# Two-layer trunk with three gated attention branches and adaptive normalization

A Trainium2 kernel in Tile, and a series of changes to it. Each change is traced through the code, then its result is given.

Each of two layers projects a normalized hidden state into three attention branches (`fox`, `sb`, `dsa`), gates and merges them, and adds the projected result to the residual. Most matmuls use a high and a low `F32R` part of each operand, which ScalarE and VectorE make with `hi` and `lo`; TensorE accumulates them in PSUM tiles of tags `g`, `t` and `a`. The code is emitted by cooperating generators: a main sequence yields inside its matmul loops, and spawned threads resume once `self.now`, advanced by `mm` and `tp`, has passed their delay or a condition such as `has` holds. That emission order fixes which write a read depends on, and also the order in which tiles of one tag are first written. SBUF and PSUM tiles share a fixed number of slots per tag, and a slot passes on when its tile's last access is done.

## The inputs

The reference program's inputs, by name, type and shape:

~~~text
x: float32 [1, 512, 1024]
c: float32 [1, 1024]
positions: int32 [1, 512]
w_ada: float32 [2, 1024, 3072]
b_ada: float32 [2, 3072]
g_norm: float32 [2, 1024]
w_in: float32 [2, 1024, 8912]
b_fgt: float32 [2, 8]
g_kv: float32 [2, 128]
w_kv_up: float32 [2, 128, 128]
w_br_fox: float32 [2, 512, 1024]
w_br_dsa: float32 [2, 512, 1024]
w_br_sb: float32 [2, 512, 1024]
w_out: float32 [2, 1024, 1024]
g_final: float32 [1024]
~~~

## The kernel

This version passes the check below. Parts that the changes do not touch are left out, as marked.

~~~python
from contextlib import ExitStack
from collections import deque
from itertools import chain
import numpy as np
import concourse.bass as bass
import concourse.tile as tile
from concourse import mybir
from concourse.masks import make_identity
from concourse._compat import with_exitstack
F32 = mybir.dt.float32
F32R = mybir.dt.float32r
I32 = mybir.dt.int32
AF = mybir.ActivationFunctionType
ALU = mybir.AluOpType
P = 128
D = 1024
S = 512
KC = D // P
NB = S // P
NH = 8
HD = 64
DEPTH = 2
EPS = 1e-6
BIG = 1.0e30
SENT = -2.0e38
NEG = -3.0e38
O_FQ, O_FK, O_FV, O_FF, O_FG = 0, 512, 1024, 1536, 1544
O_DQ, O_DCKV, O_DIQ, O_DIK, O_DG = 2056, 2568, 2696, 3208, 3280
O_SQ, O_SK, O_SV, O_SG, O_MERGE = 3792, 4304, 4816, 5328, 5840
NSM = 208
class Trunk:
    def __init__(self, ctx, tc, args):
# ... lines 33 to 35 left out
        self.sb = ctx.enter_context(tc.tile_pool(name="sb", bufs=1))
        self.pp = ctx.enter_context(tc.tile_pool(name="pp", bufs=1, space=bass.MemoryType.PSUM))
        self.dr = ctx.enter_context(tc.tile_pool(name="dr", bufs=1, space=bass.MemoryType.DRAM))
# ... lines 39 to 43 left out
    def t(self, shape, dt, tag, bufs=1):
        self.n += 1
        return self.sb.tile(shape, dt, tag=tag, name=f"{tag}_{self.n}", bufs=bufs)
    def ps(self, tag, shape=(P, 512)):
        self.n += 1
        bufs = {"g": 3, "t": 4, "a": 1}[tag]
        return self.pp.tile(list(shape), F32, tag="p" + tag, name=f"p{tag}_{self.n}", bufs=bufs)
    def mm(self, o, s, m, first, last):
        self.now += int(np.prod(m.shape[1:])) / 2400.0
        self.nc.tensor.matmul(o, s, m, start=first, stop=last, skip_group_check=True)
    def tp(self, o, i, n=P):
        self.now += 0.109
        self.nc.tensor.transpose(o, i, self.ident[:n, :n])
    def mark(self, key, us=0.0):
        self.ready[key] = self.now + us
    def has(self, *key):
        return lambda: self.ready.get(key, 1e9) <= self.now
    def spawn(self, gen, us=0.0):
        self.threads.append([self.now + us, gen])
    def poll(self):
# ... lines 64 to 71 left out
    def bank(self, us):
        if min(self.tfree) > self.now:
            yield lambda: min(self.tfree) <= self.now
        self.tfree[self.tfree.index(min(self.tfree))] = self.now + us
# ... lines 76 to 90 left out
    def pin(self, ins):
        self.tc.keep_in_program_order(ins)
    def hi(self, out, in_, scale=1.0):
        self.nc.scalar.activation(out, in_, AF.Copy, scale=scale)
    def lo(self, out, in_, hi, scale=None):
        if scale is None:
            self.nc.vector.tensor_tensor(out, in_, hi.bitcast(F32), ALU.subtract)
        else:
            self.nc.vector.scalar_tensor_tensor(out, in_, scale, hi.bitcast(F32), ALU.mult, ALU.subtract)
    def load(self, src, kc):
        raw = self.t([P, 1024], F32, "raw", 3)
        n = src.shape[1]
        v = raw[:, : kc * n].rearrange("p (k n) -> p k n", k=kc)
        self.nc.sync.dma_start(v, src.rearrange("(k p) n -> p k n", p=P))
        return v
    def split(self, v):
        _, a, b = v.shape
        wh = self.t([P, 1024], F32R, "wh", 4)[:, : a * b].rearrange("p (k n) -> p k n", k=a)
        wl = self.t([P, 1024], F32R, "wl", 4)[:, : a * b].rearrange("p (k n) -> p k n", k=a)
        self.hi(wh, v)
        self.lo(wl, v, wh)
        return wh, wl
    def mm3(self, ps, sh, sl, mh, ml, first, last):
        self.mm(ps, sh, mh, first, False)
        self.mm(ps, sh, ml, False, False)
        self.mm(ps, sl, mh, False, last)
    def gemm_a(self, ps, w, x, ks=range(KC), ts=slice(0, S)):
        wh, wl = w
        xh, xl = x
        for k in ks:
            self.mm3(ps[:, ts], wh[:, k, :], wl[:, k, :], xh[k][:, ts], xl[k][:, ts], k == 0, k == KC - 1)
            yield
    def gemm_b(self, ps, ws, n, tbs, ks=range(KC)):
        for i, tb in enumerate(tbs):
            sl = slice(tb * P, tb * P + P)
            o = ps[:, i * n:(i + 1) * n]
            for k in ks:
                wh, wl = ws[k // 4]
                hh, hl = self.hH[:, k, sl], self.hL[:, k, sl]
                self.mm(o, hh, wh[:, k % 4, :], k == 0 and i == 0, False)
                self.mm(o, hh, wl[:, k % 4, :], False, False)
                self.mm(o, hl, wh[:, k % 4, :], False, k == KC - 1)
                yield
    def win(self, l, col, n):
        return self.a["w_in"][l, :, col:col + n]
    def a_unit(self, l, col):
        return self.split(self.load(self.win(l, col, P), KC))
    def b_unit(self, l, col):
        return [self.split(self.load(self.a["w_in"][l, j * 512:(j + 1) * 512, col:col + 256], 4)) for j in range(2)]
    def a_gemm(self, l, col, post):
        w = self.a_unit(l, col)
        ps = self.ps("g")
        yield from self.gemm_a(ps, w, self.h())
        post(ps)
    def b_gemm(self, l, col, tbs, post, tag="g"):
        ws = self.b_unit(l, col)
        for i in range(0, len(tbs), 2):
            ps = self.ps("g" if i else tag)
            yield from self.gemm_b(ps, ws, 256, tbs[i:i + 2])
            post(i // 2, ps)
# ... lines 151 to 161 left out
    def forget_bias(self):
        self.bf = []
        for l in range(DEPTH):
            b = self.t([NH, 1], F32, f"bf{l}")
            self.nc.sync.dma_start(b, self.a["b_fgt"][l, :].unsqueeze(1))
            self.bf.append(b)
# ... lines 168 to 187 left out
    def params(self):
        self.tp(self.prm_ps[:, 8:80], self.raw_prm, 72)
        self.nc.vector.tensor_copy(self.prm[:, 8:80], self.prm_ps[:, 8:80])
    def load_positions(self):
        self.pi = self.t([P, NB, 2], I32, "pi")
        self.nc.sync.dma_start(self.pi, self.a["positions"][0].bitcast(I32).rearrange("(b p t) -> p b t", p=P, t=2))
    def rope_tables(self):
        nc = self.nc
        pf = self.t([P, NB], F32, "pf")
        nc.vector.tensor_copy(pf, self.pi[:, :, 0])
        half = HD // 2
        freq = np.float32(10000.0) ** (-(np.arange(half, dtype=np.float32) / np.float32(half)))
        fr = self.t([P, half], F32, "fr")
        for j in range(half):
            nc.gpsimd.memset(fr[:, j:j + 1], float(freq[j]))
        self.C = self.t([P, NB, HD], F32, "ropeC")
        self.Sg = self.t([P, NB, HD], F32, "ropeS")
        sh = [P, NB, half]
        ang = self.t([P, S], F32, "rq", 2)[:, :NB * half].rearrange("p (n f) -> p n f", n=NB)
        nc.vector.tensor_tensor(ang, pf.unsqueeze(2).to_broadcast(sh), fr.unsqueeze(1).to_broadcast(sh), ALU.mult)
        two_pi = 2.0 * np.pi
        c1 = 6.28125
        c2 = float(np.float32(np.floor((two_pi - c1) * 2.0 ** 21) / 2.0 ** 21))
        c3 = float(two_pi - c1 - c2)
        magic = 12582912.0
        pim = float(np.nextafter(np.float32(np.pi), np.float32(0)))
        for quarter, dst, neg in ((0.25, self.C, 0), (0.0, self.Sg, 1)):
            k = self.t(sh, F32, "rt1")
            r = self.t(sh, F32, "rt2")
            nc.vector.tensor_scalar(k, ang, 1.0 / two_pi, quarter, ALU.mult, ALU.add)
            nc.vector.tensor_scalar(k, k, magic, magic, ALU.add, ALU.subtract)
            nc.vector.scalar_tensor_tensor(r, k, -c1, ang, ALU.mult, ALU.add)
            nc.vector.scalar_tensor_tensor(r, k, -c2, r, ALU.mult, ALU.add)
            nc.vector.scalar_tensor_tensor(r, k, -c3, r, ALU.mult, ALU.add)
            nc.vector.tensor_scalar(r, r, float(quarter * two_pi), pim, ALU.add, ALU.min)
            nc.vector.tensor_scalar(r, r, -pim, None, ALU.max)
            nc.scalar.activation(dst[:, :, half:], r, AF.Sin)
            nc.vector.tensor_scalar(dst[:, :, :half], dst[:, :, half:], -1.0 if neg else 1.0, None, ALU.mult)
    def ada_sum(self, acc, v, j, k, k0=0):
        nc = self.nc
        if k == k0:
            nc.vector.tensor_scalar(acc, v[:, j, :], self.sc[:, k:k + 1], None, ALU.mult)
        else:
            nc.vector.scalar_tensor_tensor(acc, v[:, j, :], self.sc[:, k:k + 1], acc, ALU.mult, ALU.add)
# ... lines 232 to 245 left out
    def ada(self, l, part, out, gap):
        out[part] = m = self.t([P, 8], F32, f"mod{part}", 2)
        for b in range(4):
            acc = self.t([P, 256], F32, "ada")
            for q in range(2):
                src = self.a["w_ada"][l, q * 512:(q + 1) * 512, part * D + b * 256:part * D + b * 256 + 256]
                v = self.load(src, 4)
                for j in range(4):
                    self.ada_sum(acc, v, j, 4 * q + j)
                yield gap
            yield from self.bank(1.0)
            self.ada_end(l, part, b, 256, acc, m, "t")
        self.mark(("ada", l, part), 2.0)
    def rstd(self, out, ssq, n):
        nc = self.nc
        nc.vector.tensor_scalar(out, ssq, 1.0 / n, EPS, ALU.mult, ALU.add)
        nc.gpsimd.tensor_tensor(out, out, self.mhalf[:, :out.shape[1]], ALU.pow)
    def load_x(self):
        xt = []
        for j in range(2):
            v = self.t([P, 2, D], F32, "vs", 2)
            self.nc.sync.dma_start(v, self.a["x"][0, j * 256:(j + 1) * 256, :].rearrange("(t p) d -> p t d", p=P))
            xt.append(v)
        return xt
    def spill(self, xc, k0):
        for k, v in enumerate(xc):
            self.nc.sync.dma_start(self.xd[k0 + k], v)
            yield 3.0
    def rows(self, r, tag, tbs):
        rb = self.ps(tag)
        for i, tb in enumerate(tbs):
            self.tp(rb[:, i * P:(i + 1) * P], r[:, tb:tb + 1].to_broadcast([P, P]))
        return rb
    def h(self):
        return [[x[:, k, :] for k in range(KC)] for x in (self.hH, self.hL)]
    def new_h(self):
        self.hH = self.t([P, KC, S], F32R, "hH")
        self.hL = self.t([P, KC, S], F32R, "hL")
    def scale_h(self, xc, rb, gs, shift, k, ts):
        n = ts.stop - ts.start
        t = self.t([P, S], F32, "tm", 2)[:, :n]
        self.nc.vector.scalar_tensor_tensor(t, xc[k][:, ts], gs[:, k:k + 1], rb[:, :n], ALU.mult, ALU.mult)
        self.nc.scalar.activation(self.hH[:, k, ts], t, AF.Identity, bias=shift[:, k:k + 1])
        return t
    def rest_h(self, t, shift, k, ts):
        self.nc.vector.scalar_tensor_tensor(self.hL[:, k, ts], t, shift[:, k:k + 1], self.hH[:, k, ts].bitcast(F32),
                                            ALU.add, ALU.subtract)
    def make_h(self, xc, rb, gs, shift, ks, ts):
        for k in ks:
            self.rest_h(self.scale_h(xc, rb, gs, shift, k, ts), shift, k, ts)
    def rope(self, outs, x, cb, sb):
        nc = self.nc
        _, n, _ = x.shape
        sw = lambda v: v.rearrange("p n (t f) -> p n t f", t=2)
        t1 = self.t([P, n, HD], F32, "rt1")
        t2 = self.t([P, n, HD], F32, "rt2")
        nc.vector.tensor_tensor(t1, x, cb, ALU.mult)
        nc.vector.tensor_tensor(sw(t2), sw(x)[:, :, ::-1, :], sw(sb), ALU.mult)
        for o in outs:
            nc.vector.tensor_tensor(o, t1, t2, ALU.add)
    def stack_q(self, qs, srcs, scale):
        half = (slice(0, 64), slice(64, 128))
        for i, (q, s) in enumerate(zip(qs, srcs)):
            a = half[i % 2]
            self.hi(q[a, :], s[a, :], scale)
        for i, (q, s) in enumerate(zip(qs, srcs)):
            a, b = half[i % 2], half[1 - i % 2]
            self.lo(q[b, :], s[a, :], q[a, :], scale)
    def stack_k(self, src, tags=(("kh", 5), ("kl", 5))):
        pt = self.ps("t")
        for tb in range(NB):
            self.tp(pt[:, tb * P:(tb + 1) * P], src[:, tb, :])
        kh, kl = [self.t([P, S], F32R, *x) for x in tags]
        self.hi(kh, pt)
        self.lo(kl, pt, kh)
        return kh, kl
    def small_raw(self, l, j):
        raw = self.t([P, 4, NSM], F32, "raw", 3)
        for dst, col, n in ((0, O_DCKV, 128), (128, O_DIK, 72), (200, O_FF, 8)):
            self.nc.sync.dma_start(raw[:, :, dst:dst + n],
                                   self.a["w_in"][l, j * 512:(j + 1) * 512, col:col + n].rearrange("(k p) n -> p k n", p=P))
        return raw
    def small_load(self, l, j):
        return self.split(self.small_raw(l, j))
    def small_take(self, sms, ps):
        sms.append(self.t([P, 2, NSM], F32, "tm", 2))
        self.nc.scalar.copy(sms[-1], ps[:, :2 * NSM].rearrange("p (t n) -> p t n", t=2))
    def small_post(self, l, sms):
# ... lines 334 to 340 left out
        gkv = self.t([P, 256], F32, "ada")[:, :P]
        nc.sync.dma_start(gkv, self.a["g_kv"][l:l + 1, :].to_broadcast([P, P]))
        sm = [sms[tb // 2][:, tb % 2, :] for tb in range(NB)]
        ssq = self.t([P, NB], F32, "ssq", 2)
        for tb in range(NB):
            junk = self.t([P, P], F32, "rt1")
            self.pin(nc.scalar.activation(junk, sm[tb][:, 0:P], AF.Square, accum_out=ssq[:, tb:tb + 1]))
        r = self.t([P, NB], F32, "rstd", 2)
        self.rstd(r, ssq, P)
        kn = self.t([P, NB, P], F32, "tmp", 2)
        for tb in range(NB):
            nc.vector.scalar_tensor_tensor(kn[:, tb, :], sm[tb][:, 0:P], r[:, tb:tb + 1], gkv, ALU.mult, ALU.mult)
        ik = self.t([P, NB, P], F32, "tmp", 2)
        for u in range(2):
            v = ik[:, 2 * u:2 * u + 2, :]
            self.rope([v[:, :, 0:64], v[:, :, 64:128]], sms[u][:, :, 128:192],
                      self.C[:, 2 * u:2 * u + 2, :], self.Sg[:, 2 * u:2 * u + 2, :])
        iw = self.t([P, NB, NH], F32, "iw")
        for u in range(2):
            nc.vector.tensor_scalar(iw[:, 2 * u:2 * u + 2, :], sms[u][:, :, 192:200], float(NH ** -0.5), float(HD ** -0.5),
                                    ALU.mult, ALU.mult)
        self.iw = iw
        yield 8.0
        pt = self.ps("t")
        for tb in range(NB):
            self.tp(pt[:, tb * P:(tb + 1) * P], kn[:, tb, :])
        nh = self.t([P, S], F32R, "y", 8)
        nl = self.t([P, S], F32R, "y", 8)
        self.hi(nh, pt)
        self.lo(nl, pt, nh)
        pt = self.ps("t")
        for tb in range(NB):
            self.tp(pt[:NH, tb * P:(tb + 1) * P], sm[tb][:, 200:208])
        z = self.t([NH, S], F32, "fm", 2)
        w = self.t([NH, S], F32, "fm", 2)
        self.pin(nc.scalar.activation(z, pt[:NH, :], AF.Identity, bias=self.bf[l]))
        nc.scalar.activation(w, z, AF.Abs)
        nc.scalar.activation(w, w, AF.Sigmoid)
        nc.scalar.activation(w, w, AF.Ln)
        nc.vector.scalar_tensor_tensor(z, z, 0.0, w, ALU.min, ALU.add)
        nc.vector.tensor_tensor_scan(w, z, z, 0.0, ALU.add, ALU.bypass)
        self.frow = []
        for j in range(2):
            fr = self.t([P, S], F32, "mix", 8)
            nc.scalar.dma_start(fr[0:P:32, :], w[4 * j:4 * j + 4, :])
            self.frow.append(fr)
        yield 3.0
        self.ik = self.stack_k(ik, (("y", 8), ("y", 8)))
        self.mark(("ik", l), 8.0)
        ps = self.ps("a")
        for tb in range(NB):
            s = slice(tb * P, tb * P + P)
            for i, (x, y) in enumerate(((nh, wh), (nh, wl), (nl, wh))):
                self.mm(ps[:, s], x[:, s], y, i == 0, i == 2)
        kv = ps.rearrange("p (t c) -> p t c", t=NB)
        dv = self.t([P, NB, 192], F32R, "dvs")
        self.hi(dv[:, :, 0:64], kv[:, :, 64:128])
        self.hi(dv[:, :, 128:192], kv[:, :, 64:128])
        self.lo(dv[:, :, 64:128], kv[:, :, 64:128], dv[:, :, 0:64])
        self.dv = dv
        dk = self.t([P, NB, P], F32, "tmp", 2)
        self.rope([dk[:, :, 0:64], dk[:, :, 64:128]], kv[:, :, 0:64], self.C, self.Sg)
        yield 25.0
        yield from self.bank(3.0)
        self.dk = self.stack_k(dk)
    def turn_tables(self):
        self.CT, self.ST = [self.t([P, S], F32, n) for n in ("ropeCT", "ropeST")]
        for src, dst in zip(self.both, (self.CT, self.ST)):
            pt = self.ps("t")
            for tb in range(NB):
                self.tp(pt[:, tb * P:(tb + 1) * P], src[:, tb, :, :].rearrange("p a d -> p (a d)"))
            self.nc.vector.tensor_copy(dst, pt)
    def rope_pair(self, ps, ts, scale, qs):
        nc = self.nc
        n = ts.stop - ts.start
        ps = ps[:, ts]
        t1 = self.t([P, S], F32, "rq", 2)[:, :n]
        t2 = self.t([P, S], F32, "rq", 2)[:, :n]
        for j in range(4):
            nc.scalar.copy(t2[32 * j:32 * j + 32, :], ps[32 * (j ^ 1):32 * (j ^ 1) + 32, :])
        nc.vector.tensor_tensor(t1, ps, self.CT[:, ts], ALU.mult)
        nc.vector.tensor_tensor(t2, t2, self.ST[:, ts], ALU.mult)
        nc.vector.tensor_tensor(t1, t1, t2, ALU.add)
        q = [self.t([P, S], F32R, "qst", 6)[:, :n] for _ in range(2)]
        self.stack_q(q, (t1, t1), scale)
        qs += q
    def rope_q(self, l, col, ts, scale, qs, key, tag="g"):
        for j in range(2):
            w = self.a_unit(l, col + j * P)
            ps = self.ps("g" if j else tag)
            yield from self.gemm_a(ps, w, self.h(), range(KC), ts)
            self.rope_pair(ps, ts, scale, qs)
        self.mark(key, 8.0)
    def indexer(self, l, iqs):
        nc = self.nc
        self.score = [None] + [self.t([P, (b + 1) * P], F32, f"score{b}") for b in range(1, NB)]
        yield self.has("ik", l)
        kh, kl = self.ik
        for h in range(NH):
            if h % 4 == 0:
                yield self.has("iq", l, h // 4)
            q = iqs[h // 4][h % 4]
            for b in range(1, NB):
                n = (b + 1) * P
                yield from self.bank(T_HOLD)
                ps = self.ps("t")
                st = q[:, (b - 1) * P:b * P]
                self.mm(ps[:, :n], st, kh[:, :n], True, False)
                self.mm(ps[:, :n], st, kl[:, :n], False, True)
                r = self.t([P, 512], F32, "tmp", 2)
                nc.scalar.activation(r[:, :n], ps[:, :n], AF.Relu)
                s = self.score[b]
# ... lines 453 to 457 left out
                yield IDX_GAP
            self.mark(("ix", l, h))
        for b in range(1, NB):
            d = self.score[b][:, b * P:(b + 1) * P]
# ... lines 462 to 504 left out
    def sb_block(self, b, q, kh, kl):
# ... lines 506 to 520 left out
        return s
    def head(self, l, kind, h, prev, y, block, vst, done):
        pr = []
        for b in range(NB):
            if b == 1 and prev:
                yield self.has("t", *prev)
            yield from self.bank(T_HOLD)
            pr.append(block(b))
            yield QK_GAP
        self.mark(("qk", l, kind, h))
        yield SM_GAP if kind == "sb" else SM_GAP + 1.2
        yield lambda: not self.av_busy
        self.av_busy = True
        av = self.ps("a")
        th, tl = {}, {}
        for kb in range(NB + 1):
            if kb < NB:
# ... lines 538 to 540 left out
                for qb in range(kb, NB):
                    self.tp(pt[:, (qb - kb) * P:(qb - kb + 1) * P], pr[qb][:, kb * P:(kb + 1) * P])
                th[kb] = self.t([P, 512], F32R, "pt", 4)
                tl[kb] = self.t([P, 512], F32R, "pt", 4)
                self.hi(th[kb][:, :n], pt[:, :n])
                self.lo(tl[kb][:, :n], pt[:, :n], th[kb][:, :n])
                if kb == 1:
                    self.mark(("t", l, kind, h))
            if kb:
                k = kb - 1
# ... lines 551 to 557 left out
        if h % 2:
            self.spawn(done())
    def gate_tile(self, ps):
        nc = self.nc
        th = self.t([P, S], F32, "tmp", 2)
        nc.scalar.activation(th, ps, AF.Tanh, scale=0.5)
        g = self.t([P, S], F32, "gt", 2)
        nc.vector.scalar_tensor_tensor(g, th, 1.0, ps, ALU.add, ALU.mult)
        return g
    def take_av(self, y, o, av):
        nc = self.nc
        a = slice(64 * o, 64 * o + 64)
        b = slice(64 - 64 * o, 128 - 64 * o)
        nc.scalar.copy(y[a, :], av[b, :])
        nc.vector.tensor_tensor(y[a, :], y[a, :], av[a, :], ALU.add)
    def finish_pair(self, l, kind, p, gs, y, ys, wait):
        nc = self.nc
        yield lambda: p in gs
        g = gs[p]
        nc.vector.tensor_tensor(y, y, g, ALU.mult)
        if wait:
            yield wait
        yh = self.t([P, S], F32R, "y", 8)
        yl = self.t([P, S], F32R, "y", 8)
        self.hi(yh, y)
        self.lo(yl, y, yh)
        ys[p] = (yh, yl)
        self.mark((kind, l, "y", p), 4.0)
    def values(self, l, col, u, out, key):
        nc = self.nc
        out[u] = vs = self.t([P, NB, 4 * P], F32R, "vs", 2)
        def post(i, ps):
            pv = ps.rearrange("p (a b d) -> p a b d", a=4, b=2)
            dst = vs[:, 2 * i:2 * i + 2, :].rearrange("p t (a b d) -> p (t a) b d", a=2, b=4)
            self.hi(dst[:, :, 0::3, :], pv)
            self.lo(dst[:, :, 1:3, :], pv, dst[:, :, 0::3, :])
            if i:
                self.mark(key, 3.0)
        yield from self.b_gemm(l, col + u * 256, range(NB), post)
    def pair_q(self, ps, scale, q):
        q += [self.t([P, S], F32R, "qst", 6) for _ in range(2)]
        self.stack_q(q, (ps, ps), scale)
    def pair_k(self, ps, k):
        half = (slice(0, 64), slice(64, 128))
        for o in range(2):
            kh = self.t([P, S], F32R, "kh", 5)
            kl = self.t([P, S], F32R, "kl", 5)
            self.nc.gpsimd.memset(kl[half[1 - o], :].bitcast(F32), 0.0)
            k.append((kh, kl))
        for (kh, _), a in zip(k, half):
            self.hi(kh[a, :], ps[a, :])
        for (kh, kl), a in zip(k, half):
            self.lo(kl[a, :], ps[a, :], kh[a, :])
        for (kh, _), a, b in zip(k, half, half[::-1]):
            self.hi(kh[b, :], kh[a, :].bitcast(F32))
    def pair(self, l, kind, cols, p, scale, st):
        q, k = st[p] = ([], [])
        yield from self.a_gemm(l, cols[0] + p * P, lambda ps: self.pair_q(ps, scale, q))
        yield from self.a_gemm(l, cols[1] + p * P, lambda ps: self.pair_k(ps, k))
        self.mark((kind, l, "pair", p), 5.0)
    def silu(self, l, col, p, gs):
        def post(ps):
            gs[p] = self.gate_tile(ps)
        yield from self.a_gemm(l, col + p * P, post)
    def gate(self, l, b, m, th):
        yield from self.a_gemm(l, O_MERGE + b * D + m * P,
                               lambda ps: self.nc.scalar.activation(th, ps, AF.Tanh, scale=0.5))
    def merge(self, l, b, m, wname, ys, th, wb):
        nc = self.nc
        if m % 2 == 0:
            wb[:] = self.split(self.load(self.a[wname][l, :, m * P:m * P + 256], 4))
        py = self.ps("g")
        wh, wl = wb
        c = slice((m % 2) * P, (m % 2) * P + P)
        for k in range(4):
            self.mm3(py, wh[:, k, c], wl[:, k, c], ys[k][0], ys[k][1], k == 0, k == 3)
            yield
        nc.vector.scalar_tensor_tensor(th, th, 1.0, py, ALU.add, ALU.mult)
        if b:
            nc.vector.tensor_tensor(self.mix[m], self.mix[m], th, ALU.add)
    def project(self, l, gate, out, st):
        nc = self.nc
        last = l + 1 == DEPTH
        mH, mL = [], []
        for m in range(KC):
            mH.append(self.t([P, S], F32R, *(("kh", 5) if m < 5 else ("kl", 5))))
            mL.append(self.t([P, S], F32R, *(("qst", 6) if m < 6 else ("pt", 4))))
            self.hi(mH[m], self.mix[m])
            self.lo(mL[m], self.mix[m], mH[m])
        xc = st["xc"] = []
        acc = self.t([P, S], F32, "fm", 2)
        r = st["r"] = self.t([P, NB], F32, "rstd", 2)
        rows = [self.t([P, 2, D], F32, "vs", 2) for _ in range(2)] if last else None
        wu, pss, xrs = {}, {}, {}
        nh = 4
        def rest(m, ts):
            ps, xn = pss[m][:, ts], xc[m][:, ts]
            nc.vector.scalar_tensor_tensor(xn, ps, gate[:, m:m + 1], xrs[m][:, ts], ALU.mult, ALU.add)
            if m == 0:
# ... lines 657 to 661 left out
            if last:
                nc.scalar.activation(xn, xn, AF.Copy, scale=self.prm[:, 72 + m:73 + m])
                yield 2.0
                pt = self.ps("t")
                for tb in range(ts.start // P, ts.stop // P):
                    self.tp(pt[:, tb * P:(tb + 1) * P], xc[m][:, tb * P:(tb + 1) * P])
                for u in range(ts.start // 256, ts.stop // 256):
                    nc.scalar.copy(rows[u][:, :, m * P:(m + 1) * P],
# ... lines 670 to 672 left out
            if m == KC - 1:
# ... lines 674 to 680 left out
                if last:
                    for i in range(2):
                        o = rows[u][:, i, :]
                        tb = 2 * u + i
                        nc.vector.tensor_scalar(o, o, r[:, tb:tb + 1], None, ALU.mult)
                        nc.sync.dma_start(out[0, tb * P:(tb + 1) * P, :], o)
                else:
                    yield 2.5
# ... lines 689 to 692 left out
                    self.make_h(xc, rb, mod[1], mod[0], range(KC), slice(u * 256, u * 256 + 256))
                self.mark(("h", l + 1, u), 0.0)
        for half in (None, 0, 1):
            for m in (range(KC - nh) if half is None else range(KC - nh, KC)):
                ts = slice(0, S) if half is None else slice(half * 256, half * 256 + 256)
                if not half:
                    wu[m] = self.split(self.load(self.a["w_out"][l, :, m * P:(m + 1) * P], KC))
                    xrs[m] = self.t([P, S], F32, "yf", 4)
                    nc.scalar.dma_start(xrs[m], self.xd[m])
                    xc.append(self.t([P, S], F32, "mix", 8))
                    pss[m] = self.ps("t" if m > 4 and m % 2 else "g")
                yield from self.gemm_a(pss[m], wu[m], (mH, mL), range(KC), ts)
                self.spawn(rest(m, ts))
    def first_layer(self, fox, posts, mod):
        nc, xt = self.nc, self.xt
        w_ada, w_in = self.a["w_ada"][0], self.a["w_in"][0]
        gates = O_MERGE
        singles = (fox[0], fox[1], fox[2], gates + 256)
        homes = (("qst", 6), ("kh", 5), ("kl", 5), ("yf", 4))
        wt = [[self.t([P, 1024], F32R, tag, 4).rearrange("p (k n) -> p k n", k=KC) for tag in ("wh", "wl")]
              for _ in singles]
        raws, ada = {}, {}
        def load_single(i, j):
            v = raws[i, j] = self.t([P, 4, P], F32, *homes[i])
            nc.sync.dma_start(v, w_in[j * 512:(j + 1) * 512, singles[i]:singles[i] + P].rearrange("(k p) n -> p k n", p=P))
        def load_gates(b):
            v = raws["g", b] = self.t([P, 2, 256], F32, *(("yf", 4) if b % 2 else ("kh", 5)))
            nc.sync.dma_start(v, w_in[b * 256:(b + 1) * 256, gates:gates + 256].rearrange("(k p) n -> p k n", p=P))
        def load_ada(b):
            ada[b] = []
            for k in range(KC):
                home = ("y", 8) if b % 2 == 0 else ("tmp", 2) if k < 2 else ("gt", 2) if k < 4 else ("pt", 4)
                ada[b].append(self.t([P, 2, 256], F32, *home))
                src = w_ada[k * P:(k + 1) * P, 0:2 * D].rearrange("p (t n) -> p t n", t=2)[:, :, b * 256:b * 256 + 256]
                nc.sync.dma_start(ada[b][k], src)
        load_single(0, 0)
        load_ada(0)
# ... lines 730 to 740 left out
        def turn(k, tbs):
            for tb in tbs:
                self.tp(pts[k][:, tb * P:(tb + 1) * P], xt[tb // 2][:, tb % 2, k * P:(k + 1) * P])
        def take(k):
            (nc.vector.tensor_copy if k in (0, 1, 3, 5) else nc.scalar.copy)(xc[k], pts[k])
        for tb in range(NB):
            junk = self.t([P, D], F32, "wh", 4)
            nc.scalar.activation(junk, xt[tb // 2][:, tb % 2, :], AF.Square, accum_out=ssq[:, tb:tb + 1])
        for k in range(7):
            turn(k, (0, 1))
# ... lines 751 to 756 left out
        take(2)
        pts.append(self.ps("t"))
        turn(7, range(NB))
        for k in range(3, KC):
            take(k)
        rb = self.ps("t")
        for tb in range(NB):
            self.tp(rb[:, tb * P:(tb + 1) * P], r[:, tb:tb + 1].to_broadcast([P, P]))
        self.new_h()
        h = self.h()
        xn = [self.t([P, 4, S], F32, "vs", 2) for _ in range(2)]
        xn = [xn[k // 4][:, k % 4, :] for k in range(KC)]
        def norm(k):
            nc.vector.tensor_tensor(xn[k], xc[k], rb, ALU.mult)
# ... lines 771 to 794 left out
        def split_single(i, b):
            c = slice(2 * b, 2 * b + 4)
            self.hi(wt[i][0][:, c, :], raws[i, b // 2])
            self.lo(wt[i][1][:, c, :], raws[i, b // 2], wt[i][0][:, c, :])
        gw = {}
        def split_gates(b):
            gw[b] = [self.t([P, 2, 256], F32R, "tm", 2), self.t([P, 2, 256], F32R, "pr3", 2)]
            self.hi(gw[b][0], raws["g", b])
            self.lo(gw[b][1], raws["g", b], gw[b][0])
        def chunks(b):
            for k in (2 * b, 2 * b + 1):
                nc.scalar.activation(self.hH[:, k, :], xn[k], AF.Identity, scale=mod[1][:, k:k + 1], bias=mod[0][:, k:k + 1])
                nc.vector.tensor_scalar(xn[k], xn[k], mod[1][:, k:k + 1], mod[0][:, k:k + 1], ALU.mult, ALU.add)
                self.lo(self.hL[:, k, :], xn[k], self.hH[:, k, :])
        pss = {u: self.ps("g") for u in range(3)}
        def unit(u, b):
            if b == 0 and u > 2:
                pss[u] = self.ps("t")
            ps = pss[u]
            for k in (2 * b, 2 * b + 1):
                if u < 4:
                    w = [x[:, k, :] for x in wt[u]]
                else:
                    w = [x[:, k - 2 * b, (u - 4) * P:(u - 3) * P] for x in gw[b]]
                self.mm3(ps, *w, h[0][k], h[1][k], k == 0, k == KC - 1)
# ... lines 820 to 823 left out
        split_gates(0)
        split_single(2, 0)
        split_single(3, 0)
        norm(2)
        norm(3)
        for b in range(4):
            if b < 2:
                load_ada(b + 2)
                if b == 0:
                    for i in range(4):
                        load_single(i, 1)
                load_gates(b + 2)
            if b == 1:
                self.load_positions()
                self.forget_bias()
                for k in range(3):
                    nc.sync.dma_start(self.xd[k], xc[k])
            for u in (0, 1, 4, 5):
                unit(u, b)
            if b < 3:
                ada_sums(b + 1)
                chunks(b + 1)
                split_gates(b + 1)
                if b == 0:
                    for i in range(4):
                        split_single(i, 2)
                if b < 2:
                    norm(2 * b + 4)
                    norm(2 * b + 5)
            else:
                ws = [self.split(v) for v in small]
                self.mix[:3] = [self.t([P, S], F32, "mix", 8) for _ in range(3)]
                for m, u in enumerate((4, 5)):
                    nc.scalar.activation(self.mix[m], pss[u], AF.Tanh, scale=0.5)
            if b == 1:
                small = [self.small_raw(0, j) for j in range(2)]
            for u in (2, 3):
                unit(u, b)
        self.rope_tables()
        self.both = []
        for src in (self.C, self.Sg):
            self.both.append(self.t([P, NB, 2, HD], F32, "yf", 4))
            nc.vector.tensor_copy(self.both[-1], src.unsqueeze(2).to_broadcast([P, NB, 2, HD]))
        posts[0](pss[0])
        posts[1](pss[1])
        nc.scalar.activation(self.mix[2], pss[3], AF.Tanh, scale=0.5)
        posts[2](pss[2])
        return xc, ws
    def opening(self, l, fox, st, gs, xc, mod):
        q, k = st[0] = ([], [])
        sms = []
        def take_gate(ps):
            gs[0] = self.gate_tile(ps)
        post = (lambda ps: self.pair_q(ps, -0.125, q), lambda ps: self.pair_k(ps, k), take_gate)
        if l == 0:
            with self.tc.manual_schedule(engines={mybir.EngineType.DVE, mybir.EngineType.Activation, mybir.EngineType.Pool}):
                xc, ws = self.first_layer(fox, post, mod)
        h = self.h()
        sps = [self.ps("t") for _ in range(2)]
        if l == 0:
            for u in range(2):
                for kc in range(KC):
                    yield from self.gemm_b(sps[u], ws, NSM, (2 * u, 2 * u + 1), (kc,))
                self.small_take(sms, sps[u])
            self.turn_tables()
            self.spawn(self.small_post(l, sms), 2.0)
            self.spawn(self.spill(xc[3:], 3), 1.0)
            self.mark(("fox", l, "pair", 0), 0.0)
            return
        else:
            ws = [self.small_load(l, j) for j in range(2)]
            wu = [self.a_unit(l, c) for c in fox[:2]]
            pss = [self.ps("g") for _ in range(2)]
            for u in range(2):
                if u:
                    yield self.has("h", l, 1)
                ts = slice(u * 256, u * 256 + 256)
                for kc in range(KC):
                    yield from self.gemm_b(sps[u], ws, NSM, (2 * u, 2 * u + 1), (kc,))
                    for i in range(2):
                        yield from self.gemm_a(pss[i], wu[i], h, (kc,), ts)
                self.small_take(sms, sps[u])
                if u:
                    self.spawn(self.small_post(l, sms), 2.0)
                    for i in range(2):
                        post[i](pss[i])
            wu.append(self.a_unit(l, fox[2]))
            pss.append(self.ps("g"))
            yield from self.gemm_a(pss[2], wu[2], h)
        post[2](pss[2])
        self.mark(("fox", l, "pair", 0), 3.0)
    def attention(self, l, L):
        self.av_busy = False
        prev = None
        self.spawn(self.indexer(l, L["iq"]))
        for kind, scale, period in (("fox", -0.125, FOX_T), ("sb", 0.125, SB_T), ("dsa", -0.125, DSA_T)):
            st, gs, ys = L[kind]
            den = y = None
            for h in range(NH):
                p, o = h // 2, h % 2
                if kind == "dsa":
                    yield self.has("dq", l, h // 4)
                    q = L["dq"][h // 4][h % 4]
                    vst = lambda kb, o=o: self.dv[:, kb, 64 * o:64 * o + P]
                else:
                    yield self.has(kind, l, "pair", p)
                    yield self.has("v" + kind, l, h // 4)
                    q, k = st[p][0][o], st[p][1]
                    vst = lambda kb, h=h, vs=L["v" + kind]: vs[h // 4][:, kb, (h % 4) * P:(h % 4 + 1) * P]
                if o == 0:
                    y = self.t([P, S], F32, "yf", 4)
                    den = None if kind == "sb" else self.t([P, 2, NB], F32, "den", 2)
                if kind == "fox":
                    block = lambda b, h=h, q=q, k=k[o], d=den[:, o, :]: self.fox_block(h, b, q, *k, d)
                elif kind == "sb":
                    block = lambda b, q=q, k=k[o]: self.sb_block(b, q, *k)
                else:
                    block = lambda b, q=q, d=den[:, o, :]: self.dsa_block(b, q, d)
                wait = {"fox": None, "sb": self.has("merged", l, 0), "dsa": self.has("merged", l, 2)}[kind]
                done = lambda kind=kind, p=p, gs=gs, y=y, ys=ys, wait=wait: self.finish_pair(
                    l, kind, p, gs, y, ys, wait)
                self.spawn(self.head(l, kind, h, prev, y, block, vst, done))
                prev = (l, kind, h)
                yield period
    def later(self, l, mod, nxt):
        parts = [(l, 2, mod)] + ([(l + 1, 0, nxt), (l + 1, 1, nxt)] if l + 1 < DEPTH else [])
        for ll, part, out in parts:
            yield from self.ada(ll, part, out, 400.0 / (8 * len(parts)))
    def layer(self, l, xc, mod, nxt, out, carry):
        fox, sb = (O_FQ, O_FK, O_FG), (O_SQ, O_SK, O_SG)
        L = {k: ({}, {}, {}) for k in ("fox", "sb", "dsa")}
        L.update(iq=[[], []], dq=[[], []], vfox={}, vsb={})
        F, B, A = L["fox"], L["sb"], L["dsa"]
        self.mix = [None] * KC
        yield from self.opening(l, fox, F[0], F[1], xc, mod)
        self.spawn(self.attention(l, L))
        self.spawn(self.later(l, mod, nxt), 40.0)
        diq = lambda u: self.rope_q(l, O_DIQ + u * 256, slice(P, S), 1.0, L["iq"][u], ("iq", l, u), "g" if u else "t")
        dq = lambda u: self.rope_q(l, O_DQ + u * 256, slice(0, S), -0.125, L["dq"][u], ("dq", l, u))
        val = lambda kind, col, u: self.values(l, col, u, L["v" + kind], ("v" + kind, l, u))
        pair = lambda kind, cols, p, scale: self.pair(l, kind, cols, p, scale, L[kind][0])
        silu = lambda kind, col, p: self.silu(l, col, p, L[kind][1])
        def gate0(m):
            if self.mix[m]:
                return
            self.mix[m] = self.t([P, S], F32, "mix", 8)
            yield from self.gate(l, 0, m, self.mix[m])
# ... lines 971 to 976 left out
        for p in (1, 2, 3):
            yield from pair("fox", fox, p, -0.125)
            yield from silu("fox", O_FG, p)
            yield from gate0(2 * p - 1)
            if p < 3:
                yield from gate0(2 * p)
        yield from val("sb", O_SV, 0)
        yield from pair("sb", sb, 0, 0.125)
        yield from silu("sb", O_SG, 0)
        yield from pair("sb", sb, 1, 0.125)
        yield from silu("sb", O_SG, 1)
        yield from val("sb", O_SV, 1)
# ... lines 989 to 992 left out
        for m in range(KC):
            if m == 2:
                yield from pair("sb", sb, 2, 0.125)
                yield from silu("sb", O_SG, 2)
            if m == 6:
                yield from pair("sb", sb, 3, 0.125)
                yield from silu("sb", O_SG, 3)
            yield from self.merge(l, 0, m, "w_br_fox", F[2], self.mix[m], wb)
        self.mark(("merged", l, 0))
        yield self.has("qk", l, "sb", 5)
        yield from dq(0)
        yield from silu("dsa", O_DG, 0)
        ths = [None] * KC
        def gate2(m):
            ths[m] = self.t([P, S], F32, "tm", 2)
            yield from self.gate(l, 2, m, ths[m])
        v1 = [None, None]
        def gate1(m):
            if m % 4 == 0:
                v1[m // 4] = self.t([P, 4, S], F32, "vs", 2)
            yield from self.gate(l, 1, m, v1[m // 4][:, m % 4, :])
# ... lines 1014 to 1018 left out
        for m in range(KC):
# ... lines 1020 to 1030 left out
            yield from self.merge(l, 2, m, "w_br_sb", B[2], ths[m], wb)
        self.mark(("merged", l, 2))
        for m in range(G1, KC):
            yield from gate1(m)
# ... lines 1035 to 1053 left out
    def run(self, out):
        self.xd = self.dr.tile([KC, P, S], F32, name="xd")
# ... lines 1056 to 1060 left out
IDX_GAP, TOPK_GAP = 1.3, 4.0
QK_GAP, SM_GAP, AV_GAP, T_HOLD = 1.6, 2.0, 3.2, 4.0
FOX_T, SB_T, DSA_T, G1 = 15.0, 13.0, 14.0, 3
@with_exitstack
def trunk_kernel(ctx: ExitStack, tc: tile.TileContext, args, out):
    Trunk(ctx, tc, args).run(out)
_INS = ["x", "c", "positions", "w_ada", "b_ada", "g_norm", "w_in", "b_fgt", "g_kv", "w_kv_up",
        "w_br_fox", "w_br_dsa", "w_br_sb", "w_out", "g_final"]
_OUTS = [((1, S, D), "float32")]
def kernel(**inputs):
# ... lines 1071 to 1077 left out
    for name in _INS:
# ... lines 1079 to 1082 left out
        args[name] = nc.dram_tensor(f"in_{name}_dram", a.shape, _mybir.dt.from_np(a.dtype), kind="ExternalInput").ap()
    outs = []
    for i, (shape, dtype) in enumerate(_OUTS):
        dt = _mybir.dt.from_np(_np.dtype(dtype))
        outs.append(nc.dram_tensor(f"out_{i}_dram", shape, dt, kind="ExternalOutput").ap())
# ... lines 1088 to 1093 left out
~~~

## The check

Each version is built for the chip and then run in the instruction-level simulator with its race detector on. The run must end, and the outputs must be finite and agree with the reference within bounds. A version can fail by a data race (a PSUM bank conflict among them), a semaphore race, a deadlock, NaN or inf, wrong values, a read of memory that it has not written, or a refusal by the build. The simulator fills memory that was never written with NaN and refuses most reads of bytes that still belong to an earlier tile. Tile gives a tile its slot at its first write; tiles of one tag take their slots in the order in which the code first writes them, while other ready work may be reordered; a deadlock over slots is found when the kernel is built.

## Change 1, to the kernel above

~~~diff
--- before.py
+++ after.py
@@ -386,7 +386,7 @@
             self.frow.append(fr)
         yield 3.0
         self.ik = self.stack_k(ik, (("y", 8), ("y", 8)))
-        self.mark(("ik", l), 8.0)
+        self.mark(("ik", l), 5.0)
         ps = self.ps("a")
         for tb in range(NB):
             s = slice(tb * P, tb * P + P)
@@ -400,15 +400,18 @@
         self.dv = dv
         dk = self.t([P, NB, P], F32, "tmp", 2)
         self.rope([dk[:, :, 0:64], dk[:, :, 64:128]], kv[:, :, 0:64], self.C, self.Sg)
-        yield 25.0
+        yield 12.0
         yield from self.bank(3.0)
         self.dk = self.stack_k(dk)
     def turn_tables(self):
         self.CT, self.ST = [self.t([P, S], F32, n) for n in ("ropeCT", "ropeST")]
-        for src, dst in zip(self.both, (self.CT, self.ST)):
+        for src, dst in ((self.C, self.CT), (self.Sg, self.ST)):
+            both = self.t([P, NB, 2, HD], F32, "tmp", 2)
+            self.nc.vector.tensor_copy(both, src.unsqueeze(2).to_broadcast([P, NB, 2, HD]))
+            yield 4.0
             pt = self.ps("t")
             for tb in range(NB):
-                self.tp(pt[:, tb * P:(tb + 1) * P], src[:, tb, :, :].rearrange("p a d -> p (a d)"))
+                self.tp(pt[:, tb * P:(tb + 1) * P], both[:, tb, :, :].rearrange("p a d -> p (a d)"))
             self.nc.vector.tensor_copy(dst, pt)
     def rope_pair(self, ps, ts, scale, qs):
         nc = self.nc
@@ -885,9 +888,9 @@
                 for kc in range(KC):
                     yield from self.gemm_b(sps[u], ws, NSM, (2 * u, 2 * u + 1), (kc,))
                 self.small_take(sms, sps[u])
-            self.turn_tables()
             self.spawn(self.small_post(l, sms), 2.0)
             self.spawn(self.spill(xc[3:], 3), 1.0)
+            self.spawn(self.turn_tables())
             self.mark(("fox", l, "pair", 0), 0.0)
             return
         else:
~~~

The change makes `turn_tables` a spawned generator that widens each table into a `tmp` tile and yields before transposing it, keeps `self.both`, and shortens two `small_post` delays. Two things are to be checked: whether the two `tmp` slots pass among `both`, `kn`, `ik` and `dk` without a cyclic wait, and whether `self.CT` and `self.ST` are written before the first `rope_pair` reads them.

Tag `tmp` has two slots. `turn_tables` is spawned with no delay and `small_post` with 2.0, so the first writes come in the order first `both`, `kn`, `ik`, and, after `yield 4.0`, second `both`. The first `both` is freed by its own transposes. `kn` and `ik` then hold both slots, and the second `both` is next in line.

`kn` is freed by transposes behind `yield 8.0`, 10.0 after the spawn, and `ik` by `stack_k` later still. The second `both` is transposed after two waits of 4.0, at 8.0, so its PSUM `pt` tile precedes theirs in tag order. The circle closes: `tensor_copy(both, ...)` waits for the slot of `kn` or `ik`; their transposes write later `pt` tiles; those wait for the second `both`'s `pt` tile; that tile's first write reads `both`.

The tables are a second fault. `diq(0)`, on a `t` tile behind the filled `g` slots, reaches `rope_pair` after 24 × 384 / 2400 = 3.84, before the 4.0 that precedes the write of `self.CT`. The slot deadlock is met first, at build.

Verdict: it deadlocks.

Result: the version deadlocked.

~~~text
DeadlockException: Deadlock detected!
Tile tmp_187_926 (needed by I-927, InstTensorCopy from kernel.py::410) is waiting for a slot of tag 'tmp' of pool 'sb' (bufs=2); all of that tag's slots are held by tmp_171_861, tmp_172_866.
Tile wh_263_1322 (needed by I-1324, InstActivation from kernel.py::94) is waiting for a slot of tag 'wh' of pool 'sb' (bufs=4); all of that tag's slots are held by wh_194_965, wh_197_971, wh_221_1152, wh_239_1226.
Tile raw_330_1640 (needed by I-1641, InstDMACopy from kernel.py::104) is waiting for a slot of tag 'raw' of pool 'sb' (bufs=3); all of that tag's slots are held by raw_262_1320, raw_265_1326, raw_310_1560.
If the tiles on a line above must be live at the same time, raise bufs= for their tag or give some of them another tag.
[cut]
~~~

## Change 2, to the kernel above

~~~diff
--- before.py
+++ after.py
@@ -386,7 +386,7 @@
             self.frow.append(fr)
         yield 3.0
         self.ik = self.stack_k(ik, (("y", 8), ("y", 8)))
-        self.mark(("ik", l), 8.0)
+        self.mark(("ik", l), 5.0)
         ps = self.ps("a")
         for tb in range(NB):
             s = slice(tb * P, tb * P + P)
@@ -400,15 +400,18 @@
         self.dv = dv
         dk = self.t([P, NB, P], F32, "tmp", 2)
         self.rope([dk[:, :, 0:64], dk[:, :, 64:128]], kv[:, :, 0:64], self.C, self.Sg)
-        yield 25.0
+        yield 12.0
         yield from self.bank(3.0)
         self.dk = self.stack_k(dk)
     def turn_tables(self):
         self.CT, self.ST = [self.t([P, S], F32, n) for n in ("ropeCT", "ropeST")]
-        for src, dst in zip(self.both, (self.CT, self.ST)):
+        for src, dst in ((self.C, self.CT), (self.Sg, self.ST)):
+            both = self.t([P, NB, 2, HD], F32, "tmp", 2)
+            self.nc.vector.tensor_copy(both, src.unsqueeze(2).to_broadcast([P, NB, 2, HD]))
+            yield 4.0
             pt = self.ps("t")
             for tb in range(NB):
-                self.tp(pt[:, tb * P:(tb + 1) * P], src[:, tb, :, :].rearrange("p a d -> p (a d)"))
+                self.tp(pt[:, tb * P:(tb + 1) * P], both[:, tb, :, :].rearrange("p a d -> p (a d)"))
             self.nc.vector.tensor_copy(dst, pt)
     def rope_pair(self, ps, ts, scale, qs):
         nc = self.nc
@@ -860,10 +863,6 @@
             for u in (2, 3):
                 unit(u, b)
         self.rope_tables()
-        self.both = []
-        for src in (self.C, self.Sg):
-            self.both.append(self.t([P, NB, 2, HD], F32, "yf", 4))
-            nc.vector.tensor_copy(self.both[-1], src.unsqueeze(2).to_broadcast([P, NB, 2, HD]))
         posts[0](pss[0])
         posts[1](pss[1])
         nc.scalar.activation(self.mix[2], pss[3], AF.Tanh, scale=0.5)
@@ -885,9 +884,9 @@
                 for kc in range(KC):
                     yield from self.gemm_b(sps[u], ws, NSM, (2 * u, 2 * u + 1), (kc,))
                 self.small_take(sms, sps[u])
-            self.turn_tables()
             self.spawn(self.small_post(l, sms), 2.0)
             self.spawn(self.spill(xc[3:], 3), 1.0)
+            self.spawn(self.turn_tables())
             self.mark(("fox", l, "pair", 0), 0.0)
             return
         else:
~~~

The change drops `self.both` from `first_layer`, has a spawned `turn_tables` widen each table into a `tmp` tile with a yield before its transposes, and shortens two `small_post` delays. Two things are to be checked: whether every `rope_pair` comes in code order after the writes of `self.CT` and `self.ST`, and whether `both`, `kn`, `ik` and `dk` share the two `tmp` slots without a cyclic wait.

`rope_q` tests no condition for the tables and `turn_tables` sets no mark. `diq(0)`, which takes a `t` tile because `pss` has filled the three `g` slots, calls `rope_pair` after 24 matmuls of 384 columns, 3.84 on `self.now`. The write of `self.CT` lies behind a `yield 4.0`, and that of `self.ST` behind two. The first read is thus emitted before its write. This fault would show only when instructions execute.

The build meets the slots sooner. `tmp` has two. The first `both` is written on the first resume, `kn` and `ik` after the 2.0 delay of `small_post`, and the second `both` after the first `yield 4.0`. Once the first `both` has been transposed, `kn` and `ik` hold both slots.

`kn` is transposed at 2.0 + 8.0 = 10.0 and `ik` after that; the second `both` at 4.0 + 4.0 = 8.0. Its PSUM `pt` tile therefore comes first in tag order. The second copy waits for `kn` or `ik`, their transposes wait for that `pt` tile to be first written, and its first write reads the second `both`. No step can move.

Verdict: it deadlocks.

Result: the version deadlocked.

~~~text
DeadlockException: Deadlock detected!
Tile tmp_185_922 (needed by I-923, InstTensorCopy from kernel.py::410) is waiting for a slot of tag 'tmp' of pool 'sb' (bufs=2); all of that tag's slots are held by tmp_169_857, tmp_170_862.
Tile wh_261_1318 (needed by I-1320, InstActivation from kernel.py::94) is waiting for a slot of tag 'wh' of pool 'sb' (bufs=4); all of that tag's slots are held by wh_192_961, wh_195_967, wh_219_1148, wh_237_1222.
Tile raw_328_1636 (needed by I-1637, InstDMACopy from kernel.py::104) is waiting for a slot of tag 'raw' of pool 'sb' (bufs=3); all of that tag's slots are held by raw_260_1316, raw_263_1322, raw_308_1556.
If the tiles on a line above must be live at the same time, raise bufs= for their tag or give some of them another tag.
[cut]
~~~

## Change 3, to the kernel above

~~~diff
--- before.py
+++ after.py
@@ -386,7 +386,7 @@
             self.frow.append(fr)
         yield 3.0
         self.ik = self.stack_k(ik, (("y", 8), ("y", 8)))
-        self.mark(("ik", l), 8.0)
+        self.mark(("ik", l), 3.0)
         ps = self.ps("a")
         for tb in range(NB):
             s = slice(tb * P, tb * P + P)
@@ -400,7 +400,7 @@
         self.dv = dv
         dk = self.t([P, NB, P], F32, "tmp", 2)
         self.rope([dk[:, :, 0:64], dk[:, :, 64:128]], kv[:, :, 0:64], self.C, self.Sg)
-        yield 25.0
+        yield 5.0
         yield from self.bank(3.0)
         self.dk = self.stack_k(dk)
     def turn_tables(self):
@@ -614,7 +614,7 @@
         q, k = st[p] = ([], [])
         yield from self.a_gemm(l, cols[0] + p * P, lambda ps: self.pair_q(ps, scale, q))
         yield from self.a_gemm(l, cols[1] + p * P, lambda ps: self.pair_k(ps, k))
-        self.mark((kind, l, "pair", p), 5.0)
+        self.mark((kind, l, "pair", p), 3.0)
     def silu(self, l, col, p, gs):
         def post(ps):
             gs[p] = self.gate_tile(ps)
~~~

The change shortens the delays on the `ik` mark, before `stack_k(dk)`, and on the `pair` mark. Two things are to be checked: whether `stack_k(dk)` and `pair_k` take their `kh` and `kl` slots in an order that leaves no cyclic wait, and whether `self.ik` and the tiles in `st[p]` are written in code order before the indexer and heads use them.

`stack_k` and `pair_k` contain no `yield`, so each takes its `kh` and `kl` tiles in one unbroken stretch of code: one of each for `dk`, two of each for a pair. Among these, both tags therefore have the same owners in the same order, wherever `yield 5.0` places `dk`. With five slots per tag, `dk` leaves four, which is two pairs; once two pairs of a layer are live, the next waits for the tiles of the pair two before it. Those are read by heads `2p` and `2p + 1`, whose operand `k` is `st[p][1]` of their own pair, never a later one. Each of these waits points to an earlier owner whose readers need no later one, and the `kh` and `kl` slots by themselves form no circle.

`mark` stores `self.now + us`, and `has` compares that time with `self.now`, with `1e9` for an absent key. `self.ik = self.stack_k(...)` stands before its mark, and both `a_gemm` calls, with `pair_q` and `pair_k` inside, stand before the `pair` mark. The indexer tests `self.has("ik", l)` before it unpacks `self.ik`; `attention` tests `self.has(kind, l, "pair", p)` before it takes `st[p]`. A delay of 3.0 keeps every write ahead of its reads in code order.

Verdict: it passes the check.

Result: the version passed the check.

## Change 4, to the kernel above

~~~diff
--- before.py
+++ after.py
@@ -386,7 +386,7 @@
             self.frow.append(fr)
         yield 3.0
         self.ik = self.stack_k(ik, (("y", 8), ("y", 8)))
-        self.mark(("ik", l), 8.0)
+        self.mark(("ik", l), 5.0)
         ps = self.ps("a")
         for tb in range(NB):
             s = slice(tb * P, tb * P + P)
@@ -405,10 +405,13 @@
         self.dk = self.stack_k(dk)
     def turn_tables(self):
         self.CT, self.ST = [self.t([P, S], F32, n) for n in ("ropeCT", "ropeST")]
-        for src, dst in zip(self.both, (self.CT, self.ST)):
+        for src, dst in ((self.C, self.CT), (self.Sg, self.ST)):
+            both = self.t([P, NB, 2, HD], F32, "tmp", 2)
+            self.nc.vector.tensor_copy(both, src.unsqueeze(2).to_broadcast([P, NB, 2, HD]))
+            yield 4.0
             pt = self.ps("t")
             for tb in range(NB):
-                self.tp(pt[:, tb * P:(tb + 1) * P], src[:, tb, :, :].rearrange("p a d -> p (a d)"))
+                self.tp(pt[:, tb * P:(tb + 1) * P], both[:, tb, :, :].rearrange("p a d -> p (a d)"))
             self.nc.vector.tensor_copy(dst, pt)
     def rope_pair(self, ps, ts, scale, qs):
         nc = self.nc
@@ -885,9 +888,9 @@
                 for kc in range(KC):
                     yield from self.gemm_b(sps[u], ws, NSM, (2 * u, 2 * u + 1), (kc,))
                 self.small_take(sms, sps[u])
-            self.turn_tables()
             self.spawn(self.small_post(l, sms), 2.0)
             self.spawn(self.spill(xc[3:], 3), 1.0)
+            self.spawn(self.turn_tables())
             self.mark(("fox", l, "pair", 0), 0.0)
             return
         else:
~~~

The change spawns `turn_tables` as a generator that widens each table into a `tmp` tile and yields before transposing it, keeps `self.both`, and shortens the `ik` mark's delay. Two things are to be checked: whether `self.CT` and `self.ST` are both written before the first `rope_pair` reads them, and whether `both`, `kn`, `ik` and the indexer's `r` share two `tmp` slots without a cyclic wait.

The write of `self.CT` follows one `yield 4.0` in the spawned thread, and that of `self.ST` follows two. `rope_q` tests no mark for them. `diq(0)`, which takes a `t` tile because `pss` has filled the `g` slots, enters `rope_pair` after 24 × 384 / 2400 = 3.84 on `self.now`. Both tables are read before they are written, a fault that needs an executed instruction to show.

The slots stop the build before that. `tmp` has two, and its first writes come in the order first `both` (no delay), `kn` and `ik` (2.0), second `both` (after 4.0). With the first `both` transposed and freed, `kn` and `ik` fill the tag.

The second `both` is transposed after 4.0 + 4.0 = 8.0, `kn` only after 2.0 + 8.0 = 10.0, and `ik` later in `stack_k`. So the second `both`'s PSUM `pt` tile must be first written before those that receive `kn` and `ik`. Its write reads `both`; `both` waits for a slot of `kn` or `ik`; their transposes wait behind that `pt` tile. The indexer's `r`, gated by the `ik` mark, comes after this closed circle.

Verdict: it deadlocks.

Result: the version deadlocked.

~~~text
DeadlockException: Deadlock detected!
Tile tmp_187_926 (needed by I-927, InstTensorCopy from kernel.py::410) is waiting for a slot of tag 'tmp' of pool 'sb' (bufs=2); all of that tag's slots are held by tmp_171_861, tmp_172_866.
Tile wh_262_1319 (needed by I-1321, InstActivation from kernel.py::94) is waiting for a slot of tag 'wh' of pool 'sb' (bufs=4); all of that tag's slots are held by wh_194_965, wh_197_971, wh_221_1152, wh_239_1226.
Tile raw_330_1638 (needed by I-1639, InstDMACopy from kernel.py::104) is waiting for a slot of tag 'raw' of pool 'sb' (bufs=3); all of that tag's slots are held by raw_261_1317, raw_264_1323, raw_307_1547.
If the tiles on a line above must be live at the same time, raise bufs= for their tag or give some of them another tag.
[cut]
~~~
